# A change to a kernel

A Trainium2 kernel in raw Bass. Each change is traced through the code before it is run; then its result is given, and at the end why.

## The inputs

From the reference program:

~~~python
D_MODEL = 1024
BATCH = 1
SEQ = 512
DEPTH = 1
N_ATTN_HEADS = 8
HEAD_DIM = 64
ATTN_WIDTH = N_ATTN_HEADS * HEAD_DIM
N_CONV_GROUPS = 8
CONV_GROUP_DIM = 64
CONV_WIDTH = N_CONV_GROUPS * CONV_GROUP_DIM
CONV_KSIZE = 3
D_FF = 2816
Q_BLOCK = 128
N_SUBLAYERS = 3
N_MOD = 3
EPS = 1e-6
FFN_RES_WEIGHT = 0.5
MIX_IN_WIDTH = 3 * CONV_WIDTH + 3 * ATTN_WIDTH + 2 * D_MODEL
CHUNK = 64
PLE_DIM = 256
GMLP_GROUPS = 8
GMLP_GROUP_DIM = 128
GMLP_WIDTH = GMLP_GROUPS * GMLP_GROUP_DIM
GMLP_BLOCK = 128
FOX_HEADS = 16
FOX_HEAD_DIM = 64
FOX_WIDTH = FOX_HEADS * FOX_HEAD_DIM
CONV_WIDTH_2 = 3
N_BRANCH = 2
IN_COLS = 2 * GMLP_WIDTH + 3 * FOX_WIDTH + FOX_HEADS + N_BRANCH * D_MODEL
_drawn_inputs = setup_inputs
def setup_inputs(seed=0):
    out = dict(first_inputs(seed))
    for name, value in second_inputs(seed + 1).items():
        if name != "x":
            out[name + "_2"] = value
    return out
def setup_inputs(seed=0):
    import zlib
    import numpy as np
    out = dict(_drawn_inputs(seed))
    spreads = {}
    factors = {'norm1_g': 8.0,
     'norm2_g': 6.278,
     'b_merge': 8.0,
     'norm3_g': 45.82,
     'norm_mix_g_2': 4.313,
     'gmlp_ln_g_2': 8.0,
     'gmlp_ln_b_2': 8.0,
     'norm_ffn_g_2': 12.215,
     'conv_b_2': 12.459,
     'norm_ple_g_2': 200.0,
     'norm_final_g_2': 22.534,
     'gmlp_b_s_2': 3.014,
     'p_2': 8.0,
     'w_ple_2': 8.0,
     'w_ple_gate_2': 8.0}
    for name, (base, spread) in spreads.items():
        noise = np.random.default_rng([zlib.crc32(name.encode()), seed]).standard_normal(out[name].shape)
        drawn = base * np.exp(spread * noise) if base else spread * noise
        out[name] = __import__('jax').numpy.asarray(drawn.astype(out[name].dtype))
    for name, factor in factors.items():
        out[name] = (out[name] * factor).astype(out[name].dtype)
    return out
~~~

## The kernel

This version passes the check below. Parts that the changes do not touch are left out, as marked.

~~~python
from contextlib import ExitStack
import numpy as np
from concourse import mybir
ACT = mybir.ActivationFunctionType
ALU = mybir.AluOpType
F32 = mybir.dt.float32
F32R = mybir.dt.float32r
BF16 = mybir.dt.bfloat16
P = 128
T = 512
D = 1024
ND = D // P
NFF = 22
HALF = NFF // 2
NB = T // P
EPS = 1e-6
# ... lines 17 to 22 stand in the diff
for _name, _n in (
    ("norm1_g", 8), ("norm2_g", 8), ("norm3_g", 8), ("final_g", 8),
    ("norm_mix_g_2", 8), ("norm_ffn_g_2", 8), ("norm_ple_g_2", 8), ("norm_final_g_2", 8),
    ("gmlp_ln_g_2", 8), ("b_ada", 72), ("b_merge", 16), ("conv_w", 12), ("conv_w_2", 132),
    ("conv_b_2", 44),
# ... lines 28 to 37 left out
class Queue:
# ... lines 39 to 42 left out
    def wait(self, *tokens):
        for sem, value in tokens:
            if self.seen.get(id(sem), 0) < value:
                self.seen[id(sem)] = value
                self.prog.append((None, sem.handle, value))
    def do(self, fn, sig=True):
        if not sig:
            self.prog.append((fn, None, 0))
            return None
        self.prog.append((fn, self.sem.handle, 1))
        return self.sem.bump(1)
    def dma(self, fn, sem):
        self.prog.append((fn, sem.handle, 16))
        return sem.bump(16)
# ... lines 57 to 66 left out
        self.name, self.hi, self.lo = name, hi, lo
        self.tok_h, self.tok_l, self.slot = tok_h, tok_l, slot
class Pair:
    def __init__(self, hi, lo, n):
        self.hi, self.lo = hi, lo
        self.tok_h = [[None, None] for _ in range(n)]
        self.tok_l = [[None, None] for _ in range(n)]
    def set(self, k, th, tl):
        self.tok_h[k] = [th, th]
        self.tok_l[k] = [tl, tl]
# ... lines 77 to 83 left out
HALVES = (slice(0, T // 2), slice(T // 2, T))
def block_kernel(nc, io):
# ... lines 86 to 89 left out
    def semaphore(name):
        return Sem(ctx.enter_context(nc.semaphore(name)))
    at = 0
    hres = sb("hres", [P, ND, T], F32, at); at += 16 * KB
    u_hi = sb("u_hi", [P, ND, T], F32R, at); at += 16 * KB
    u_lo = sb("u_lo", [P, ND, T], F32R, at); at += 16 * KB
    w_raw = [sb(f"w_raw{i}", [P, 1024], F32, at + 4 * KB * i) for i in range(N_RAW)]; at += 4 * KB * N_RAW
# ... lines 97 to 109 left out
    gmul = const("gmul_t", [P, 3 * ND], F32)
# ... lines 111 to 116 left out
    negone = const("negone_t", [P, P], F32)
    negtri_r = const("negtri_r", [P, P], F32R)
    negone_r = const("negone_r", [P, P], F32R)
    ones = const("ones_t", [P, 1], F32)
    one_row = const("one_row", [1, P], F32)
    eps = const("eps_t", [P, 1], F32)
    eps2 = const("eps2_t", [P, 1], F32)
    rt = const("rt_t", [P, NB], F32)
    inv = const("inv_t", [P, NB], F32)
    rt2 = const("rt2_t", [P, NB], F32)
    inv2 = const("inv2_t", [P, NB], F32)
    b_f = const("b_f_t", [16, 1], F32)
# ... lines 129 to 135 left out
    cact = const("cact_t", [P, D], F32)
    arena = (cat + 63) // 64 * 64
    assert base + arena + 86 * KB <= nc.sbuf_usable_end, base + arena + 86 * KB - nc.sbuf_usable_end
    def ar(name, shape, dt, kb):
        return sb(name, shape, dt, arena + int(kb * KB))
    sq = [ar(f"sq{i}", [P, T], F32, 64 + 2 * i) for i in range(2)]
    sq2 = [ar(f"sqb{i}", [P, T], F32, 76 + 2 * i) for i in range(2)]
# ... lines 143 to 154 stand in the diff
    ff_a = [ar(f"ff_a{i}", [P, T], F32, 50 + 2 * i) for i in range(3)]
    ff_c = [ar(f"ff_c{i}", [P, T], F32, 56 + 2 * i) for i in range(3)]
    q_a = ar("q_a", [P, 4, T], F32, 0)
    k_a = ar("k_a", [P, 4, T], F32, 8)
    v_a = ar("v_a", [P, NB, T], F32, 16)
# ... lines 160 to 186 left out
    e_t = ar("e_t", [P, ND, P], F32, 16)
    ws = ar("ws", [P, ND, P], F32, 20)
# ... lines 189 to 198 left out
    ple = ar("ple", [P, ND, T], F32, 44)
    sg_t = [ar(f"sg_t{i}", [P, T], F32, 60 + 2 * i) for i in range(2)]
    out_t = ar("out_t", [P, ND, T], F32, 0)
    bank = [ctx.enter_context(nc.psum_tensor(f"bank{i}", [P, T], F32)) for i in range(8)]
    bank_free = [[] for _ in range(8)]
    ncs = nc.dram_tensor("ncs_scratch", [16, T], F32, kind="Internal").ap()
    ple_d = nc.dram_tensor("ple_scratch", [P, ND, T], F32, kind="Internal").ap()
    e_d = nc.dram_tensor("e_scratch", [P, ND, P], F32, kind="Internal").ap()
    sp = Queue(None)
    pe = Queue(semaphore("s_pe"))
    act = Queue(semaphore("s_act"))
    dve = Queue(semaphore("s_dve"))
    pool = Queue(semaphore("s_pool"))
    def mm(out, lhsT, rhs, start, stop, sig=False):
        return pe.do(lambda e: e.matmul(out, lhsT, rhs, start=start, stop=stop, skip_group_check=True), sig)
    def tr(out, in_, sig=False):
        return pe.do(lambda e: e.transpose(out, in_, ident[:, :]), sig)
    def actv(out, in_, func, **kw):
        return act.do(lambda e: e.activation(out, in_, func, **kw))
    def tt(out, a, b, op, q=dve):
        return q.do(lambda e: e.tensor_tensor(out, a, b, op))
    def stt(out, a, s, b, op0, op1):
        return dve.do(lambda e: e.scalar_tensor_tensor(out, a, s, b, op0, op1))
    def ts(out, a, s1, s2, op0, op1=None):
        if op1 is None:
            return dve.do(lambda e: e.tensor_scalar(out, a, s1, s2, op0=op0))
        return dve.do(lambda e: e.tensor_scalar(out, a, s1, s2, op0=op0, op1=op1))
    def recip(out, a):
        return dve.do(lambda e: e.reciprocal(out, a))
    def fill(q, ap, value):
        return q.do(lambda e: e.memset(ap, value))
    def copy(out, a):
        return dve.do(lambda e: e.tensor_copy(out, a))
    def table(i):
        act.do(lambda e: e.add_instruction(mybir.InstLoadActFuncSet(
            name=nc.get_next_instruction_name(), engine=mybir.EngineType.Activation, ins=[], outs=[],
            act_func_set_id=i)), sig=False)
    def f32(ap):
        return ap.bitcast(F32)
# ... lines 238 to 252 stand in the diff
    mod_tok = {}
    def weight(name, src, n=1024):
        stream.append(("w", name, src, n))
    def ada(col):
        stream.append(("a", col, io["w_ada"][col], D))
    def load_next():
        i = st["load"]
# ... lines 260 to 290 stand in the diff
    def pump():
        while st["prep"] < len(stream) and st["prep"] != st["hold"]:
            if stream[st["prep"]][0] == "w" and split_free[st["split"] % N_SPLIT] is None:
                return
            prep_next()
    def take(name):
        if st["take"] >= len(ready):
            pump()
        t = ready[st["take"]]
        st["take"] += 1
        assert t.name == name, (t.name, name)
        return t
    def release(tile, tok):
        split_free[tile.slot] = [tok]
    class Banks:
        def __init__(self, ids):
            self.ids, self.i = ids, 0
        def next(self):
            b = self.ids[self.i % len(self.ids)]
            self.i += 1
            return b
    def open_bank(b):
        pe.wait(*bank_free[b])
        bank_free[b] = None
    def one(b, piece, part, rhs, half, start, stop):
        kc, tile, col = piece
        c = FULL if half is None else HALVES[half]
        w = (tile.lo if part == 1 else tile.hi)[:, col:col + P]
        x = (rhs.lo if part == 2 else rhs.hi)[:, kc, c]
        toks = (rhs.tok_l if part == 2 else rhs.tok_h)[kc]
        pe.wait(tile.tok_l if part == 1 else tile.tok_h)
        pe.wait(*(toks if half is None else toks[half:half + 1]))
        return mm(bank[b][:, c], w, x, start, stop, sig=stop)
    def single(b, pieces, rhs, half=None, tail=0):
        open_bank(b)
        cut = len(pieces) - tail
        order = [(p, part) for part in (0, 1, 2) for p in pieces[:cut]]
# ... lines 328 to 330 left out
    class Outer:
        def __init__(self, outs, rhs):
            self.outs, self.rhs = outs, rhs
            for b, _ in outs:
                open_bank(b)
        def chunk(self, k, half=None):
            toks = []
            for b, pieces in self.outs:
                for part in (0, 2, 1):
                    start = k == 0 and part == 0 and half != 1
                    stop = k == len(pieces) - 1 and part == 1
                    t = one(b, pieces[k], part, self.rhs, half, start, stop)
                toks.append(t)
            self.toks = toks
# ... lines 345 to 349 left out
    def chunks(tile, n=ND, col=0):
        return [(k, tile, col + P * k) for k in range(n)]
# ... lines 352 to 360 left out
    def natural(names, lhs, banks, evac):
        bs = [banks.next() for _ in range(NB)]
        for b in bs:
            open_bank(b)
        toks = [None] * NB
        for j, name in enumerate(names):
            tile = take(name)
            for x in range(2):
                k = 2 * j + x
                for i, b in enumerate(bs):
                    for part in (0, 2, 1):
# ... lines 372 to 376 left out
                        t = mm(bank[b][:, :], a, w, k == 0 and part == 0, k == 2 * len(names) - 1 and part == 1,
                               sig=end)
                        if end:
                            toks[i] = t
# ... lines 381 to 383 left out
        for i, (b, tok) in enumerate(zip(bs, toks)):
            evac(i, b, tok)
    def drain(gen):
        for _ in gen:
            pass
    def weave(main, steps, per, skip=0):
        due = float(skip)
        alive = True
        for s in [[]] + steps:
            for f in s:
                f()
            while alive and due >= 1:
                due -= 1
                try:
                    next(main)
                except StopIteration:
                    alive = False
            due += per
        drain(main)
    h_tok = [[None, None] for _ in range(ND)]
    ssq_last = [[None, None], [None, None]]
# ... lines 405 to 411 stand in the diff
        for x in range(2 if fold else 1):
            kw = {"scale": vec("final_g", d)} if x else {}
            if d == 0:
                act.wait(*ssq_free[x])
                t = actv(ssq[x][:, c], hres[:, d, c], ACT.Square, **kw)
                ssq_last[x] = [t, t]
                continue
            s = d % 2
            dst = (sq, sq2)[x][s][:, c]
            for h in hs:
# ... lines 422 to 429 stand in the diff
            else:
                for h in hs:
                    last_sq[x][h] = t
    def sums(half, fold=False):
        out = bank[6 + half]
        open_bank(6 + half)
        pe.wait(set_tok)
        first = True
        groups = [[(ssq[0], ones, 0)], [(sq[1], ones, 0)]]
        if fold:
            groups[0] += [(ssq[1], ones, 2), (ssq[0], eps, 2)]
            groups[1] += [(sq2[1], ones, 2), (sq[1], eps, 2)]
        for late, group in enumerate(groups):
            for x in range(2 if fold else 1):
                pe.wait((last_sq if late else ssq_last)[x][half])
            for i in range(2):
                c = 256 * half + P * i
                for tile, w, col in group:
                    end = late == 1 and i == 1 and (tile, w, col) == group[-1]
                    t = mm(out[:, 256 + col + i:257 + col + i], tile[:, c:c + P], w[:, :], first, bool(late), sig=end)
                    first = False
        for x in range(2 if fold else 1):
            sq_free[x][1][half] = [t]
            ssq_free[x] = [t]
        return t
    def inverse(half, tok, fold=False):
        b = 6 + half
        c = slice(2 * half, 2 * half + 2)
        act.wait(tok)
        t2 = None
        if fold:
            t = actv(rt2[:, c], bank[b][:, 258:260], ACT.Sqrt, scale=1.0 / D, bias=eps2[:, :])
            dve.wait(t)
            t2 = recip(inv2[:, c], rt2[:, c])
        t = actv(rt[:, c], bank[b][:, 256:258], ACT.Sqrt, scale=1.0 / D, bias=eps[:, :])
        dve.wait(t)
        t = recip(inv[:, c], rt[:, c])
        return t2 if fold else t, t
    def spread(half, col, toks, start):
        b = 6 + half
        pe.wait(id_tok, *toks)
        for i in range(2):
            w = col[:, 2 * half + i:2 * half + i + 1].to_broadcast([P, P])
            t = mm(bank[b][:, P * i:P * (i + 1)], w, ident[:, :], start and i == 0, True, sig=i == 1)
        return t
    class Normed:
# ... lines 476 to 486 left out
        def high(self, d):
            c, s = HALVES[self.half], d % 4
            dve.wait(self.inv_tok, h_tok[d][self.half], *u0_free[s])
            x = u0[s][:, :]
            self.tx = stt(x, hres[:, d, c], self.gain(d), bank[6 + self.half][:, 0:256], ALU.mult, ALU.mult)
            act.wait(self.tx, *self.free)
            dst = self.u.hi[:, d, c]
# ... lines 494 to 500 left out
        def low(self, d):
            c, s = HALVES[self.half], d % 4
            x, hi = u0[s][:, :], f32(self.u.hi[:, d, c])
            dve.wait(self.u.tok_h[d][self.half], *self.free)
# ... lines 505 to 512 left out
    def last_halves(last, rhs, banks, evac, fold=False):
        table(SQRT)
        for d, pieces, _ in last:
# ... lines 516 to 541 left out
    def boundary(last, rhs, banks, evac, gain, shift, names, fold=False):
# ... lines 543 to 546 left out
        for d, b, tok in ends:
            evac(d, b, tok, 1)
        tiles = [take(x) for x in names]
        bs = [banks.next() for _ in tiles]
# ... lines 551 to 567 left out
        for t, tok in zip(tiles, p.toks):
# ... lines 569 to 575 left out
    def swiglu(m, bg, tg, bu, tu, s):
        act.wait(tg, *s_free[s])
        t1 = actv(ff_s[s][:, :], bank[bg][:, :], ACT.Silu)
        bank_free[bg] = [t1]
        dve.wait(t1, tu, *a_free[s])
        t2 = tt(ff_a[s][:, :], ff_s[s][:, :], bank[bu][:, :], ALU.mult)
        bank_free[bu] = [t2]
        s_free[s] = [t2]
        return t2
    def conv_into(dst, b, tok, m):
# ... lines 586 to 588 left out
        for k in (1, 0):
            n = 2 - k
            dve.wait(t)
            t = stt(dst[:, n:T], bank[b][:, 0:T - n], w[k], dst[:, n:T], ALU.mult, ALU.add)
        bank_free[b] = [t]
        return t
    def convglu(m, bg, tg, bu, tu, s):
        act.wait(*s_free[s])
        t1 = conv_into(ff_s[s][:, :], bg, tg, m)
        act.wait(*c_free[s])
        t2 = conv_into(ff_c[s][:, :], bu, tu, NFF + m)
# ... lines 600 to 602 left out
        t2 = tt(ff_a[s][:, :], ff_s[s][:, :], ff_c[s][:, :], ALU.mult)
        s_free[s] = c_free[s] = [t2]
        return t2
    def ffn_tiles(tag, w_gu, w_dn, first=0, between=lambda: None):
        for h in range(2):
            for m in range(HALF * h, HALF * (h + 1)):
                if m >= first:
                    weight(f"{tag}g{m}", io[w_gu][m])
                    weight(f"{tag}u{m}", io[w_gu][NFF + m])
                between()
            for d in range(ND):
# ... lines 614 to 620 stand in the diff
                m = HALF * h + i
                b2, t2 = list(bs[2 * m:2 * m + 2]), list(toks[2 * m:2 * m + 2])
                for x in "gu"[len(b2):]:
                    t = take(f"{tag}{x}{m}")
                    b = banks.next()
                    tok = finish(single(b, chunks(t), u))
                    release(t, tok)
                    b2.append(b)
                    t2.append(tok)
                s = m % 3
                t = glue(m, b2[0], t2[0], b2[1], t2[1], s)
                th, tl = split_to(act_hi[:, i, :], act_lo[:, i, :], ff_a[s][:, :], t, act_free[0])
# ... lines 633 to 639 stand in the diff
                pieces = [(k, ta, P * k) for k in range(6)] + [(6 + k, tb, P * k) for k in range(5)]
                if h == 1 and d == ND - 1:
                    return [(d, pieces, (ta, tb))], a
                b = banks.next()
                tok = finish(single(b, pieces, a, tail=1 if d == 0 else 0))
                release(ta, tok)
                release(tb, tok)
                evac(h, d, b, tok)
                if h == 0 or d < ND - 2:
                    pump()
            act_free[0] = (tok,)
    def last_dense(names, rhs, banks, evac):
        tiles = [take(x) for x in names[:3]]
        bs = [banks.next() for _ in tiles]
        p = Outer([(b, chunks(t)) for b, t in zip(bs, tiles)], rhs)
        for k in range(ND):
            p.chunk(k)
        for i, (b, t, tok) in enumerate(zip(bs, tiles, p.toks)):
            release(t, tok)
            evac(i, b, tok)
        pump()
        drain(dense([(i, names[i]) for i in range(3, 6)], rhs, banks, evac))
        tiles = [take(x) for x in names[6:]]
        return [(6 + i, chunks(t), (t,)) for i, t in enumerate(tiles)]
    def residual(d, b, tok, half, col=None):
        c = FULL if half is None else HALVES[half]
        dve.wait(tok, *(h_tok[d] if half is None else h_tok[d][half:half + 1]))
        if col is None:
            t = tt(hres[:, d, c], bank[b][:, c], hres[:, d, c], ALU.add)
        else:
            t = stt(hres[:, d, c], bank[b][:, c], col, hres[:, d, c], ALU.mult, ALU.add)
        bank_free[b] = [t]
        for h in ((0, 1) if half is None else (half,)):
            h_tok[d][h] = t
    def mod_col(s, n, d):
        return (3 * s + n) * ND + d
    first_cols = [mod_col(0, n, d) for d in range(ND) for n in (0, 1)]
    ada_left = [mod_col(s, n, d) for s, n in ((0, 2), (1, 0), (1, 1), (1, 2), (2, 0), (2, 1), (2, 2))
                for d in range(ND)]
    def some_ada():
        if ada_left:
            ada(ada_left.pop(0))
    weight("pt", io["pt"])
# ... lines 683 to 698 stand in the diff
    for k in range(4):
        weight(f"mv{k}", io["w_mix_v"][k])
    for c in range(4):
        for j in (8 + c, 4 + c, c):
            weight(f"m{j}", io["w_mix"][j])
            some_ada()
    for j in range(24, 32):
        weight(f"m{j}", io["w_mix"][j])
        some_ada()
    for j in range(4):
        weight(f"co{j}", io["w_co"][j])
    for j in range(4):
        weight(f"ao{j}", io["w_ao"][j])
    for j in range(32, 40):
        weight(f"m{j}", io["w_mix"][j])
    for j in range(ND):
        weight(f"wo{j}", io["w_o1"][j])
    assert not ada_left
    ffn_tiles("2", "w_gu_2", "w_dn_2")
    for j in range(16, 20):
        weight(f"n{j}", io["w_in"][j])
    for x in range(2):
        for k in range(4):
            weight(f"nz{x}{k}", io["w_in_z"][x, k])
# ... lines 723 to 733 left out
    for j in range(8):
        weight(f"ng{j}", io["w_in_g"][j])
    for j in range(8):
        weight(f"ba{j}", io["w_ba"][j])
    for j in range(8):
        weight(f"bb{j}", io["w_bb"][j])
    for j in range(8, 16):
        weight(f"ng{j}", io["w_in_g"][j])
    for j in range(8):
        weight(f"xo{j}", io["w_o2"][j])
    ffn_tiles("3", "w_gu_3", "w_dn_3")
    for j in range(8):
        weight(f"pg{j}", io["w_pg"][j])
    in_sems = []
    def load(q, dst, src, *waits):
        q.wait(*waits)
        s = semaphore(f"s_in{len(in_sems)}")
        in_sems.append(s)
        return q.dma(lambda e: e.dma_start(dst, src), s)
    c_tok = load(act, cact[:, :], io["c"].to_broadcast([P, D]))
    vec_tok = load(act, vecs[:, :], io["vecs"])
    id_tok = load(act, ident[:, :], io["ident"])
    load_next()
    load_next()
    for i in range(4):
# ... lines 759 to 779 stand in the diff
    pool.wait(t)
    mask_tok = pool.do(lambda e: e.affine_select(mask_b[:, :], mask_b[:, :], [[-1, P]], ALU.is_ge, 1e30,
                                                 base=0, channel_multiplier=1))
    t = fill(pool, mask1_b[:, :], 0.0)
    pool.wait(t)
    mask1_tok = pool.do(lambda e: e.affine_select(mask1_b[:, :], mask1_b[:, :], [[1, P]], ALU.is_gt, -1e30,
                                                  base=0, channel_multiplier=-1))
    act.wait(set_tok, c_tok)
    c_tok = actv(cact[:, :], cact[:, :], ACT.Silu)
    dve.wait(vec_tok, c_tok)
    act.wait(vec_tok)
# ... lines 791 to 799 stand in the diff
    ple_tok = []
    def embed(d):
        b = banks.next()
        w = wt[d // 4]
        tok = finish(single(b, chunks(w, 2, 256 * (d % 4)), pt))
        if d % 4 == 3:
# ... lines 806 to 857 stand in the diff
        dve.wait(mod_tok[c])
        return stt(dst, mod[:, c:c + 1], 1.0, vec(f"norm{s + 1}_g", d), ALU.add, ALU.mult)
    def gains(s):
        for d in range(ND):
            t = gain_of(s, d)
        dve.wait(t)
        return lambda d: gmul[:, ND * s + d:ND * s + d + 1]
    def shifts(s):
        def one(d):
            c = mod_col(s, 0, d)
            act.wait(mod_tok[c])
            dve.wait(mod_tok[c])
            return mod[:, c:c + 1]
        return one
# ... lines 872 to 910 stand in the diff
        for t, tok in zip(tiles, p.toks):
            release(t, tok)
        toks += p.toks
    def gate_half(s, x):
        c = mod_col(s, 2, 0)
        for d in range(ND):
            dve.wait(mod_tok[c + d])
        t = ts(gres[:, ND * x:ND * (x + 1)], mod[:, c:c + ND], 0.5, None, ALU.mult)
        dve.wait(t)
    def ff_evac(s, x, fold=False):
        def evac(h, d, b, tok, half=None):
            if h == 0 and d == 0:
                gate_half(s, x)
            residual(d, b, tok, half, gres[:, ND * x + d:ND * x + d + 1])
# ... lines 925 to 934 stand in the diff
        act.wait(tok)
        q_tok[i] = actv(q_a[:, i, :], bank[b][:, :], ACT.Copy, scale=0.125)
        bank_free[b] = [q_tok[i]]
    def evac_k(i, b, tok):
        act.wait(tok)
        k_tok[i] = actv(k_a[:, i, :], bank[b][:, :], ACT.Copy)
        bank_free[b] = [k_tok[i]]
    for i in range(4):
        evac_q(i, bs[i], toks[i])
    drain(dense([(j - 16, f"m{j}") for j in range(16, 20)], u, banks, evac_k))
    def evac_rows(dst, toks):
        def evac(i, b, tok):
            src = bank[b][:, :].rearrange("p (g c) -> p g c", c=P)
            if i % 2 == 0:
                act.wait(tok)
                t = actv(dst(i), src, ACT.Copy)
            else:
                dve.wait(tok)
                t = copy(dst(i), src)
            toks[i] = t
            bank_free[b] = [t]
        return evac
# ... lines 957 to 962 left out
    def evac_conv(i, b, tok):
# ... lines 964 to 978 left out
        else:
# ... lines 980 to 982 left out
            th, tl = split_to(yc_hi[:, c, :], yc_lo[:, c, :], cv_y[:, :], t)
# ... lines 984 to 989 left out
        bank_free[b] = [g_tok[i]]
    banks = Banks([0, 1, 2, 3])
    A0, A1, A2, AO = 4, 5, 6, 7
    COL = {0: (A0, 0, 0), 1: (A1, 0, 512), 3: (A1, 384, 896), 2: (A2, 0, 1024)}
# ... lines 994 to 996 left out
    def scores1(h):
# ... lines 998 to 1027 left out
        for o, w, toks in ((512, 512, (z[1], z[3])), (1024, 512, (z[2], z["s"])), (0, 512, (z[0],))):
            dve.wait(*toks)
            act.wait(*toks, *hd["p_free"])
            th = actv(sp_hi[:, o:o + w], x[:, o:o + w], ACT.Copy)
            dve.wait(th, *hd["p_free"])
            tl = tt(sp_lo[:, o:o + w], x[:, o:o + w], f32(sp_hi[:, o:o + w]), ALU.subtract)
            hd["sp"][o] = (th, tl)
        hd["s3"] = z[3]
    def sticks(h):
        x = sb_t[h % 2]
        pe.wait(cst_tok, mask1_tok, set_tok)
        def minus(b, to, w, o, m):
            for part in (0, 1):
                pe.wait(hd["sp"][o // 512 * 512][part])
# ... lines 1042 to 1048 left out
        for j in (1, 3, 2):
            b, col, _ = COL[j]
# ... lines 1051 to 1056 left out
        toks = {}
# ... lines 1058 to 1064 left out
    def mix1(h):
# ... lines 1066 to 1075 left out
        if r:
            th, tl = split_to(oa_hi[:, c, :], oa_lo[:, c, :], bank[AO][:, :], t)
# ... lines 1078 to 1088 left out
    banks = Banks([0, 1, 2, 3, 4, 5, 6, 7])
# ... lines 1090 to 1106 left out
        bank_free[b] = [m_tok[d]]
# ... lines 1108 to 1111 left out
        bank_free[b] = [y_tok[d]]
    def merging(gate, bias, y, m, merged):
        def evac(d, b, tok):
# ... lines 1115 to 1122 left out
            th, tl = split_to(merged.hi[:, d, :], merged.lo[:, d, :], gate[s][:, :], t)
# ... lines 1124 to 1135 left out
    banks = Banks([0, 1, 2, 3, 4, 5])
    for d in range(ND):
        dve.wait(mod_tok[mod_col(1, 2, d)])
    def evac_wo(d, b, tok, half=None):
        residual(d, b, tok, half, mod[:, mod_col(1, 2, d):mod_col(1, 2, d) + 1])
        stat(d, half)
    last = last_dense([f"wo{j}" for j in range(ND)], merged, banks, evac_wo)
    u, bs, toks = boundary(last, merged, banks, evac_wo, gains(2), shifts(2), ["2g0", "2u0", "2g1", "2u1"])
    evac, evac_h = ff_evac(2, 1, fold=True)
    last, a = ffn("2", u, bs, toks, banks, swiglu, evac)
# ... lines 1146 to 1148 left out
    u, bs, toks = boundary(last, a, banks, evac_h, lambda d: gfold[:, d:d + 1], None,
# ... lines 1150 to 1162 left out
    def evac_qb(x):
        def evac(i, b, tok):
# ... lines 1165 to 1168 left out
    def evac_kb(x):
        def evac(i, b, tok):
# ... lines 1171 to 1177 left out
    def evac_zv(x):
        def evac(i, b, tok):
# ... lines 1180 to 1213 left out
    act.wait(t, bf_tok)
    t = actv(f_x[:, :], bank[b][0:16, :], ACT.Identity, bias=b_f[:, :])
    bank_free[b] = [t]
# ... lines 1217 to 1229 left out
    sp.wait(t)
    s_ncs = semaphore("s_ncs")
    ncs_tok = sp.dma(lambda e: e.dma_start(ncs, f_c[:, :]), s_ncs)
# ... lines 1233 to 1237 left out
    banks = Banks([0, 1, 2, 3])
    S_B, T_B, O_B = (4, 5), 6, 7
    c_sem = [semaphore(f"s_cum{i}") for i in range(2)]
# ... lines 1241 to 1243 left out
    def load_cum(h):
        s = h % 2
        sp.wait(ncs_tok, *fx["c_free"][s])
        cum_tok[h] = sp.dma(lambda e: e.dma_start(at_c[s][:, :], ncs[h:h + 1, :].to_broadcast([P, T])), c_sem[s])
    def fox_scores(x, n):
# ... lines 1249 to 1263 left out
        src, cum = bank[b][:, 0:w], at_c[h % 2][:, 0:w]
        t = dve.do(lambda e: e.tensor_tensor_reduce(pt, src, cum, 1.0, 3e38, ALU.add, ALU.min, mcol))
        bank_free[b] = [t]
# ... lines 1267 to 1270 left out
    def fox_turn(x, n):
# ... lines 1272 to 1277 left out
        dst = at_pt[x][i][:, :, :]
        src = bank[T_B][:, 0:P * (i + 1)].rearrange("p (j c) -> p j c", c=P)
# ... lines 1280 to 1282 left out
        bank_free[T_B] = [t]
        fx["t", x, n] = t
    def fox_mix(x, n):
# ... lines 1286 to 1291 left out
        for j in range(i + 1):
            pe.wait(vb_tok[x][j])
            t = mm(o, at_pt[x][i][:, j, :], v_b[x][:, j, 64 * hh:64 * hh + 64], first and j == 0, j == i,
                   sig=j == i)
        fx["t_free"][i] = [t]
        if n % 8 == 7:
# ... lines 1298 to 1301 left out
            dst = at_o[:, :, :].rearrange("p i (h c) -> p (i h) c", c=64)
            src = bank[O_B][:, :].rearrange("p (g c) -> p g c", c=64)
            fx["o", x, c] = tt(dst, src, rinv[:, :].unsqueeze(2).to_broadcast([P, 8, 64]), ALU.mult)
            bank_free[O_B] = [fx["o", x, c]]
    def fox_out(x, c):
# ... lines 1307 to 1311 left out
        th, tl = split_to(ob_hi[x][:, c, :], ob_lo[x][:, c, :], bank[T_B][:, :], t)
        ob[x].set(c, th, tl)
        bank_free[T_B] = [tl]
    def fox_steps(x):
        out = []
        for n in range(32 + 5):
            s = []
            if 2 <= n < 34:
                s.append(lambda n=n: fox_turn(x, n - 2))
            if n < 32:
                s.append(lambda n=n: fox_scores(x, n))
            if 4 <= n < 36:
                s.append(lambda n=n: fox_mix(x, n - 4))
            if n >= 12 and (n - 12) % 8 == 0:
                s.append(lambda n=n: fox_out(x, (n - 12) // 8))
            out.append(s)
        return out
    table(LOG_EXP)
# ... lines 1330 to 1336 left out
    zu_tok = [None] * ND
    def evac_zu(i, b, tok):
        act.wait(tok)
        zu_tok[i] = actv(zu[:, i, :], bank[b][:, :], ACT.Copy)
        bank_free[b] = [zu_tok[i]]
# ... lines 1342 to 1348 stand in the diff
    for g in range(ND):
        act.wait(zu_tok[g])
        zu_tok[g] = actv(zu[:, g, :], zu[:, g, :], ACT.Gelu_apprx_tanh)
    ga = Pair(ga_hi, ga_lo, ND)
    gate_tok = [None] * ND
    tmp_free = [[], [], []]
    def evac_gate2(i, b, tok):
        act.wait(tok, *(gating_end if i >= 4 else ()))
        gate_tok[i] = actv(m2[i // 4][:, i % 4, :], bank[b][:, :], ACT.Sigmoid)
        bank_free[b] = [gate_tok[i]]
    banks8 = Banks([4, 5, 6, 7])
    gating_end = []
    def gating(g):
        b = banks8.next()
        open_bank(b)
        for i in range(NB):
            pe.wait(xh_tok[i], ws_tok)
            t = mm(bank[b][:, P * i:P * (i + 1)], zv[:, g, i, :], ws[:, g, :], i == 0, True, sig=i == NB - 1)
        s = g % 3
        dst = tmp2[s][:, :].rearrange("p (i c) -> p i c", c=P)
        src = bank[b][:, :].rearrange("p (i c) -> p i c", c=P)
        ex = e_t[:, g, :].unsqueeze(1).to_broadcast([P, NB, P])
        dve.wait(t, e_tok, *tmp_free[s])
        t2 = stt(dst, src, vec("gmlp_ln_g_2", g), ex, ALU.mult, ALU.add)
        bank_free[b] = [t2]
# ... lines 1374 to 1376 left out
        th, tl = split_to(ga_hi[:, g, :], ga_lo[:, g, :], tmp2[s][:, :], t2, [t])
# ... lines 1378 to 1381 left out
    banks = Banks([0, 1, 2, 3, 4, 5])
# ... lines 1383 to 1387 left out
        bank_free[b] = [m_tok[d]]
# ... lines 1389 to 1395 left out
        bank_free[b] = [y_tok[d]]
# ... lines 1397 to 1401 left out
    def evac_xo(d, b, tok, half=None):
        residual(d, b, tok, half)
        stat(d, half)
    last = last_dense([f"xo{j}" for j in range(8)], merged, banks, evac_xo)
    u, bs, toks = boundary(last, merged, banks, evac_xo, lambda d: vec("norm_ffn_g_2", d), None,
                           ["3g0", "3u0", "3g1", "3u1"])
    def evac_ff3(h, d, b, tok, half=None):
# ... lines 1409 to 1411 left out
    last, a = ffn("3", u, bs, toks, banks, convglu, evac_ff3)
    ple_tok = load(sp, ple[:, :, :], ple_d, ple_st, *a.tok_h[HALF - 1], *a.tok_l[HALF - 1])
    u, bs, toks = boundary(last, a, banks, lambda d, b, tok, half: evac_ff3(1, d, b, tok, half),
                           lambda d: vec("norm_ple_g_2", d), None, ["pg0", "pg1", "pg2", "pg3"])
    sg_free = [[], []]
    def evac_pg(d, b, tok, half=None):
        s = d % 2
        c = FULL if half is None else HALVES[half]
        hs = (0, 1) if half is None else (half,)
# ... lines 1421 to 1423 left out
        bank_free[b] = [t]
        dve.wait(t, ple_tok)
        t = tt(x, x, ple[:, d, c], ALU.mult)
        dve.wait(t, *[h_tok[d][h] for h in hs])
        t = tt(hres[:, d, c], hres[:, d, c], x, ALU.add)
        sg_free[s] = [t]
        for h in hs:
            h_tok[d][h] = t
        stat(d, half)
    for i in range(4):
        evac_pg(i, bs[i], toks[i])
    drain(dense([(j, f"pg{j}") for j in range(4, 6)], u, banks, evac_pg))
    tiles = [take("pg6"), take("pg7")]
    last = [(6 + i, chunks(t), (t,)) for i, t in enumerate(tiles)]
    it, ends = last_halves(last, u, banks, evac_pg)
    o_tok = []
    def store(half, it):
        c = HALVES[half]
        dve.wait(it)
        for d in range(ND):
            dve.wait(h_tok[d][half])
            t = stt(out_t[:, d, c], hres[:, d, c], vec("norm_final_g_2", d), bank[6 + half][:, 0:256],
                    ALU.mult, ALU.mult)
            if d % 2:
                o_tok.append(load(sp, io["out"][:, d - 1:d + 1, c], out_t[:, d - 1:d + 1, c], t))
    for d, b, tok in ends:
        evac_pg(d, b, tok, 1)
    t = sums(1)
    it2, _ = inverse(1, t)
# ... lines 1453 to 1459 stand in the diff
            sp.run(e)
        @block.tensor
        def _(e):
            pe.run(e)
        @block.vector
        def _(e):
            dve.run(e)
        @block.scalar
        def _(e):
            act.run(e)
        @block.gpsimd
        def _(e):
            pool.run(e)
def _layout(i):
    def tiles(w):
# ... lines 1475 to 1497 left out
        "w_gu_1": tiles(i["ffn1_w_gu"][0]),
# ... lines 1499 to 1525 left out
    io = {k: nc.dram_tensor(f"in_{k}_dram", s, F32, kind="ExternalInput").ap() for k, s in shapes.items()}
# ... lines 1527 to 1536 left out
~~~

## The check

Each version is built for the chip and then run in the instruction-level simulator with its race detector on. The run must end, and the outputs must be finite and agree with the reference within bounds. A version can fail by a data race, a semaphore race, a deadlock, NaN or inf, wrong values, a read of memory that it has not written, or a refusal by the build. The simulator fills memory that was never written with NaN and refuses most reads of bytes that still belong to an earlier tile.

## Change 1, to the kernel above

~~~diff
--- before.py
+++ after.py
@@ -17,6 +17,7 @@
 KB = 1024
 SQRT, LOG_EXP = 3, 6
 N_RAW = 4
+N_MORE = 4
 N_SPLIT = 6
 VEC = {}
 NVEC = 0
@@ -143,12 +144,14 @@
     ssq = [ar("ssq0", [P, T], F32, 68), ar("ssq1", [P, T], F32, 74)]
     u0 = [ar(f"u0_{i}", [P, T // 2], F32, 70 + i) for i in range(4)]
     u0_full = [ar(f"u0f_{i}", [P, T], F32, 70 + 2 * i) for i in range(2)]
-    xn = ar("xn", [P, ND, T], F32, 0)
-    ws_s = ar("ws_s", [P, ND, P], F32, 16)
-    lnb = ar("lnb", [P, D], F32, 20)
-    bs_row = ar("bs_row", [1, D], F32, 24)
-    e_s = ar("e_s", [P, ND, P], F32, 28)
-    negtri = ar("negtri_s", [P, P], F32, 32)
+    sq4 = sq + sq2
+    inv_s = ar("inv_s", [P, T], F32, 74)
+    ws_s = ar("ws_s", [P, ND, P], F32, 80)
+    lnb = ar("lnb", [P, D], F32, 56)
+    bs_row = ar("bs_row", [1, D], F32, 60)
+    e_s = ar("e_s", [P, ND, P], F32, 64)
+    negtri = ar("negtri_s", [P, P], F32, 84)
+    raw_more = [ar(f"raw_m{i}", [P, 1024], F32, 4 * i) for i in range(N_MORE)]
     act_hi = ar("act_hi", [P, HALF, T], F32R, 0)
     act_lo = ar("act_lo", [P, HALF, T], F32R, 22)
     ff_s = [ar(f"ff_s{i}", [P, T], F32, 44 + 2 * i) for i in range(3)]
@@ -238,15 +241,20 @@
     def vec(name, i):
         c = VEC[name] + i
         return vecs[:, c:c + 1]
-    def split_to(hi, lo, src, tok, free=()):
+    def split_to(hi, lo, src, tok, free=(), q=dve):
         act.wait(tok, *free)
         th = actv(hi, src, ACT.Copy)
-        dve.wait(tok, th)
-        tl = tt(lo, src, f32(hi), ALU.subtract)
+        q.wait(tok, th)
+        tl = tt(lo, src, f32(hi), ALU.subtract, q)
         return th, tl
     stream = []
-    raw_sem = [semaphore(f"s_raw{i}") for i in range(N_RAW)]
+    raw_sem = [semaphore(f"s_raw{i}") for i in range(N_RAW + N_MORE)]
     raw_free = [[] for _ in range(N_RAW)]
+    def raw_slot(i):
+        if i < N_MORE:
+            return raw_more[i], (raw_sem[N_RAW + i], 16), []
+        i -= N_MORE
+        return w_raw[i % N_RAW], (raw_sem[i % N_RAW], 16 * (i // N_RAW + 1)), raw_free[i % N_RAW]
     split_free = [[] for _ in range(N_SPLIT)]
     st = {"load": 0, "prep": 0, "split": 0, "take": 0, "hold": 0}
     ready = []
@@ -260,31 +268,30 @@
         if i >= len(stream):
             return
         _, _, src, n = stream[i]
-        s = i % N_RAW
-        sp.wait(*raw_free[s])
-        dst = w_raw[s][:, 0:n]
-        sp.dma(lambda e: e.dma_start(dst, src), raw_sem[s])
+        raw, tok, free = raw_slot(i)
+        sp.wait(*free)
+        dst = raw[:, 0:n]
+        sp.dma(lambda e: e.dma_start(dst, src), tok[0])
         st["load"] += 1
-    def prep_next():
+    def prep_next(q=dve):
         i = st["prep"]
         kind, name, _, n = stream[i]
-        s = i % N_RAW
-        tok = (raw_sem[s], 16 * (i // N_RAW + 1))
-        raw = w_raw[s][:, 0:n]
+        raw, tok, free = raw_slot(i)
+        raw = raw[:, 0:n]
         if kind == "a":
             dve.wait(tok)
             c = VEC["b_ada"] + name
             bias, dst = vecs[:, c:c + 1], mod[:, name:name + 1]
             t = dve.do(lambda e: e.tensor_tensor_reduce(raw, raw, cact[:, :], 1.0, bias, ALU.mult, ALU.add, dst))
             mod_tok[name] = t
-            raw_free[s] = [t]
+            free[:] = [t]
         else:
             k = st["split"] % N_SPLIT
             st["split"] += 1
             hi, lo = w_hi[k][:, 0:n], w_lo[k][:, 0:n]
-            th, tl = split_to(hi, lo, raw, tok, split_free[k])
+            th, tl = split_to(hi, lo, raw, tok, split_free[k], q)
             split_free[k] = None
-            raw_free[s] = [tl]
+            free[:] = [tl]
             ready.append(Tile(name, hi, lo, th, tl, k))
         st["prep"] += 1
         load_next()
@@ -405,7 +412,7 @@
     last_sq = [[None, None], [None, None]]
     sq_free = [[[[], []], [[], []]], [[[], []], [[], []]]]
     ssq_free = [[], []]
-    def stat(d, half=None, fold=False, adder=pool):
+    def stat(d, half=None, fold=False):
         hs = (0, 1) if half is None else (half,)
         c = FULL if half is None else HALVES[half]
         act.wait(*[h_tok[d][h] for h in hs])
@@ -422,8 +429,8 @@
                 act.wait(*sq_free[x][s][h])
             t = actv(dst, hres[:, d, c], ACT.Square, **kw)
             if d < ND - 1:
-                adder.wait(t, *[ssq_last[x][h] for h in hs])
-                t = tt(ssq[x][:, c], ssq[x][:, c], dst, ALU.add, q=adder)
+                pool.wait(t, *[ssq_last[x][h] for h in hs])
+                t = tt(ssq[x][:, c], ssq[x][:, c], dst, ALU.add, q=pool)
                 for h in hs:
                     ssq_last[x][h] = t
                     sq_free[x][s][h] = [t]
@@ -614,7 +621,7 @@
                 weight(f"{tag}d{h}{d}a", io[w_dn][d, h, :, 0:768], 768)
                 weight(f"{tag}d{h}{d}b", io[w_dn][d, h, :, 768:1408], 640)
                 between()
-    def ffn(tag, u, bs, toks, banks, glue, evac):
+    def ffn(tag, u, bs, toks, banks, glue, evac, also=lambda: None):
         for h in range(2):
             a = Pair(act_hi, act_lo, HALF)
             for i in range(HALF):
@@ -633,7 +640,9 @@
                 a.set(i, th, tl)
                 a_free[s] = [th, tl]
                 pump()
-            if h == 1:
+            if h == 0:
+                also()
+            else:
                 u_free[:] = [[t2[1]], [t2[1]]]
             for d in range(ND):
                 ta, tb = take(f"{tag}d{h}{d}a"), take(f"{tag}d{h}{d}b")
@@ -683,16 +692,12 @@
     weight("ple0", io["w_ple"][0])
     weight("ple1", io["w_ple"][1])
     st["hold"] = len(stream)
-    ada(first_cols[0])
-    ada(first_cols[1])
-    for x in ("g0", "u0", "g1", None, "u1", "g2", "u2"):
-        if x:
-            weight("1" + x, io["w_gu_1"][(NFF if x[0] == "u" else 0) + int(x[1])])
-        else:
-            ada(first_cols[2])
-            ada(first_cols[3])
-    for c in first_cols[4:]:
+    first_outs = ("g0", "u0", "g1", "u1", "g2", "u2")
+    for i, c in enumerate(first_cols):
         ada(c)
+        if i in (1, 3, 5):
+            for x in first_outs[i - 1:i + 1]:
+                weight("1" + x, io["w_gu_1"][(NFF if x[0] == "u" else 0) + int(x[1])])
     ffn_tiles("1", "w_gu_1", "w_dn_1", first=3, between=some_ada)
     for j in range(12, 20):
         weight(f"m{j}", io["w_mix"][j])
@@ -759,21 +764,13 @@
         t = load(sp, hres[:, 2 * i:2 * i + 2, :], io["xt"][:, 2 * i:2 * i + 2, :])
         h_tok[2 * i] = [t, t]
         h_tok[2 * i + 1] = [t, t]
-    load_next()
-    ws_tok = load(sp, ws_s[:, :, :], io["ws"])
-    lnb_tok = load(sp, lnb[:, :], io["ln_b"].to_broadcast([P, D]))
-    bs_tok = load(sp, bs_row[:, :], io["b_s"])
-    load_next()
-    ntri_tok = load(sp, negtri[:, :], io["negtri"])
-    bf_tok = load(sp, b_f[:, :], io["b_f"])
+    for i in range(2, N_RAW + N_MORE):
+        load_next()
     fill(dve, ones[:, :], 1.0)
     fill(dve, one_row[:, :], 1.0)
     fill(dve, negone[:, :], -1.0)
     fill(dve, eps2[:, :], EPS * EPS)
     set_tok = fill(dve, eps[:, :], EPS)
-    pool.wait(ntri_tok, set_tok)
-    for o, i in ((negtri_r, negtri), (negone_r, negone)):
-        pool.do(lambda e, o=o, i=i: e.tensor_copy(o[:, :], i[:, :]))
     pool.wait(id_tok)
     cst_tok = pool.do(lambda e: e.tensor_copy(ident_b[:, :], ident[:, :]))
     t = fill(pool, mask_b[:, :], 0.0)
@@ -791,9 +788,6 @@
     banks = Banks([0, 1, 2, 3, 4, 5])
     tp = take("pt")
     wt = [take("ple0"), take("ple1")]
-    for d in range(ND):
-        for h in (None,) if d < ND - 1 else (0, 1):
-            stat(d, h, adder=dve)
     pt = Pair(tp.hi.rearrange("p (k t) -> p k t", t=T), tp.lo.rearrange("p (k t) -> p k t", t=T), 2)
     for k in range(2):
         pt.set(k, tp.tok_h, tp.tok_l)
@@ -806,52 +800,33 @@
             release(w, tok)
         if d == ND - 1:
             release(tp, tok)
-        q = dve if d % 2 else act
-        q.wait(tok)
-        t = copy(ple[:, d, :], bank[b][:, :]) if d % 2 else actv(ple[:, d, :], bank[b][:, :], ACT.Copy)
+        act.wait(tok)
+        t = actv(ple[:, d, :], bank[b][:, :], ACT.Copy)
         bank_free[b] = [t]
         ple_tok.append(t)
-    def constant(x):
-        b = banks.next()
-        open_bank(b)
-        pe.wait(ws_tok, lnb_tok, bs_tok, set_tok)
-        for i in range(4):
-            g = 4 * x + i
-            o = bank[b][:, P * i:P * (i + 1)]
-            mm(o, lnb[:, P * g:P * (g + 1)], ws_s[:, g, :], i == 0, False)
-            t = mm(o, one_row[:, :], bs_row[:, P * g:P * (g + 1)], False, True, sig=i == 3)
-        act.wait(t)
-        t = actv(e_s[:, 4 * x:4 * x + 4, :], bank[b][:, :].rearrange("p (g c) -> p g c", c=P), ACT.Copy)
-        bank_free[b] = [t]
-        return t
-    for d in range(4):
-        embed(d)
-    its = []
-    for h in range(2):
-        t, _ = inverse(h, sums(h))
-        its.append(t)
-    its = [spread(h, inv, [its[h]], False) for h in range(2)]
-    xn_tok = []
-    dve.wait(*its)
+    open_bank(6)
+    pe.wait(set_tok)
+    sq4_free = [[] for _ in sq4]
     for d in range(ND):
-        for h in range(2):
-            c = HALVES[h]
-            dve.wait(h_tok[d][h])
-            t = tt(xn[:, d, c], hres[:, d, c], bank[6 + h][:, 0:256], ALU.mult)
-            bank_free[6 + h] = [t]
-        xn_tok.append(t)
-    dve.wait(ws_tok)
-    ws_tok = fill(dve, ws_s[64:128, :, 0:64], 0.0)
+        x = sq4[d % 4]
+        act.wait(*h_tok[d], *sq4_free[d % 4])
+        t = actv(x[:, :], hres[:, d, :], ACT.Square)
+        pe.wait(t)
+        t = mm(bank[6][:, :], negone[:, :], x[:, :], d == 0, d == ND - 1, sig=True)
+        sq4_free[d % 4] = [t]
+        if d % 2:
+            embed(d // 2)
+    act.wait(t)
+    table(SQRT)
+    t = actv(inv_s[:, :], bank[6][:, :], ACT.Sqrt, scale=-1.0 / D, bias=eps[:, :])
+    bank_free[6] = [t]
+    dve.wait(t)
+    inv_tok = recip(inv_s[:, :], inv_s[:, :])
     for d in range(4, 8):
         embed(d)
-    constant(0)
-    e_tok = constant(1)
     pool.wait(*ple_tok)
     s_ple = semaphore("s_ple")
     ple_st = pool.dma(lambda e: e.dma_start(ple_d, ple[:, :, :]), s_ple)
-    pool.wait(e_tok)
-    s_e = semaphore("s_e")
-    e_st = pool.dma(lambda e: e.dma_start(e_d, e_s[:, :, :]), s_e)
     def gain_of(s, d):
         dst = gmul[:, ND * s + d:ND * s + d + 1]
         c = mod_col(s, 1, d)
@@ -872,39 +847,39 @@
     u = Pair(u_hi, u_lo, ND)
     uf = [[], []]
     bs, groups = [], []
-    def first_chunk(d):
-        while mod_col(0, 1, d) not in mod_tok:
-            prep_next()
+    def first_high(d):
         tg = gain_of(0, d)
         x = u0_full[d % 2][:, :]
-        act.wait(tg, xn_tok[d], *uf[d % 2])
-        tx = actv(x, xn[:, d, :], ACT.Identity, scale=gmul[:, d:d + 1], bias=shifts(0)(d))
+        dve.wait(tg, inv_tok, *h_tok[d], *uf[d % 2])
+        tx = stt(x, hres[:, d, :], gmul[:, d:d + 1], inv_s[:, :], ALU.mult, ALU.mult)
         act.wait(tx)
-        th = actv(u_hi[:, d, :], x, ACT.Copy)
-        return tx, th
-    def group(names):
-        for _ in names:
-            prep_next()
-        tiles = [take("1" + x) for x in names]
-        b = [banks.next() for _ in tiles]
-        bs.extend(b)
-        groups.append((Outer([(i, chunks(t)) for i, t in zip(b, tiles)], u), tiles))
-    ahead = first_chunk(0)
-    group(("g0", "u0", "g1"))
+        return tx, actv(u_hi[:, d, :], x, ACT.Identity, bias=shifts(0)(d))
+    def first_low(d, tx, th):
+        dve.wait(tx, th)
+        tl = stt(u_lo[:, d, :], u0_full[d % 2][:, :], shifts(0)(d), f32(u_hi[:, d, :]), ALU.add, ALU.subtract)
+        u.set(d, th, tl)
+        uf[d % 2] = [tl]
     for d in range(ND + 2):
         if d < ND:
-            tx, th = ahead
-            if d < ND - 1:
-                ahead = first_chunk(d + 1)
-            dve.wait(tx, th)
-            tl = tt(u_lo[:, d, :], u0_full[d % 2][:, :], f32(u_hi[:, d, :]), ALU.subtract)
-            u.set(d, th, tl)
-            uf[d % 2] = [tl]
-            groups[0][0].chunk(d)
-        if d == 0:
-            group(("u1", "g2", "u2"))
-        if d >= 2:
-            groups[1][0].chunk(d - 2)
+            prep_next()
+            if d:
+                first_low(d - 1, *ahead)
+            prep_next()
+            ahead = first_high(d)
+        elif d == ND:
+            first_low(ND - 1, *ahead)
+        if d < 3:
+            names = first_outs[2 * d:2 * d + 2]
+            for _ in names:
+                prep_next(pool)
+            tiles = [take("1" + x) for x in names]
+            b = [banks.next() for _ in tiles]
+            bs.extend(b)
+            groups.append((Outer([(i, chunks(t)) for i, t in zip(b, tiles)], u), tiles))
+        for g, (p, tiles) in enumerate(groups):
+            if 0 <= d - 1 - g < ND:
+                p.chunk(d - 1 - g)
+    groups[2][0].chunk(ND - 1)
     st["hold"] = -1
     toks = []
     for p, tiles in groups:
@@ -925,10 +900,41 @@
             if h == 1:
                 stat(d, half, fold)
         return evac, lambda d, b, tok, half: evac(1, d, b, tok, half)
-    act.wait(ple_st, e_st)
-    dve.wait(ple_st, e_st)
+    ws_tok = load(sp, ws_s[:, :, :], io["ws"])
+    lnb_tok = load(sp, lnb[:, :], io["ln_b"].to_broadcast([P, D]), ple_st)
+    bs_tok = load(sp, bs_row[:, :], io["b_s"], ple_st)
+    ntri_tok = load(sp, negtri[:, :], io["negtri"])
+    bf_tok = load(sp, b_f[:, :], io["b_f"])
+    pool.wait(ntri_tok, set_tok)
+    for o, i in ((negtri_r, negtri), (negone_r, negone)):
+        pool.do(lambda e, o=o, i=i: e.tensor_copy(o[:, :], i[:, :]))
+    def constant(x):
+        b = 6 + x
+        open_bank(b)
+        pe.wait(ws_tok, lnb_tok, bs_tok, set_tok)
+        for i in range(4):
+            g = 4 * x + i
+            o = bank[b][:, P * i:P * (i + 1)]
+            mm(o, lnb[:, P * g:P * (g + 1)], ws_s[:, g, :], i == 0, False)
+            t = mm(o, one_row[:, :], bs_row[:, P * g:P * (g + 1)], False, True, sig=i == 3)
+        act.wait(t)
+        t = actv(e_s[:, 4 * x:4 * x + 4, :], bank[b][:, :].rearrange("p (g c) -> p g c", c=P), ACT.Copy)
+        bank_free[b] = [t]
+        return t
+    e_st = []
+    def constants():
+        nonlocal ws_tok
+        dve.wait(ws_tok)
+        ws_tok = fill(dve, ws_s[64:128, :, 0:64], 0.0)
+        constant(0)
+        pool.wait(constant(1))
+        s_e = semaphore("s_e")
+        e_st.append(pool.dma(lambda e: e.dma_start(e_d, e_s[:, :, :]), s_e))
+        act.wait(*e_st)
+    act.wait(ple_st)
+    dve.wait(ple_st)
     evac, evac_h = ff_evac(0, 0)
-    last, a = ffn("1", u, bs, toks, banks, swiglu, evac)
+    last, a = ffn("1", u, bs, toks, banks, swiglu, evac, constants)
     u, bs, toks = boundary(last, a, banks, evac_h, gains(1), shifts(1), [f"m{j}" for j in range(12, 16)])
     q_tok, k_tok = [None] * 4, [None] * 4
     def evac_q(i, b, tok):
@@ -1342,7 +1348,7 @@
     weave(dense([(j, f"n{j}") for j in range(7)], u, banks, evac_zu), fox_steps(1), 7 * 24 / 37)
     drain(dense([(7, "n7")], u, banks, evac_zu))
     sp.wait(bank_free[T_B][0])
-    e_tok = load(sp, e_t[:, :, :], e_d, e_st)
+    e_tok = load(sp, e_t[:, :, :], e_d, *e_st)
     ws_tok = load(sp, ws[:, :, :], io["ws"])
     dve.wait(ws_tok)
     ws_tok = fill(dve, ws[64:128, :, 0:64], 0.0)
@@ -1453,7 +1459,7 @@
     it2 = spread(1, inv, [it2], False)
     store(0, it)
     store(1, it2)
-    sp.wait(ncs_tok, ple_st, e_st, *o_tok)
+    sp.wait(ncs_tok, ple_st, *e_st, *o_tok)
     with nc.Block() as block:
         @block.sync
         def _(e):
~~~

### Trace

1. Hunks in order.
 - Constants: adds `N_MORE = 4`.
 - Arena: drops `xn`. Adds `sq4`, `inv_s` (74-76 KB) and `raw_more` (0-16 KB). Moves `ws_s` to 80, `lnb` to 56, `bs_row` to 60, `e_s` to 64 and `negtri` to 84.
 - `split_to` gains `q`. `raw_sem` grows to 8 entries. `raw_slot(i)` picks buffer, token and free list.
 - `load_next` and `prep_next` use `raw_slot`.
 - `stat` loses `adder`. `ffn` gains `also`.
 - The first stream is re-ordered in pairs through `first_outs`.
 - The start-up issues eight loads. The constant loads move later.
 - The first norm uses bank 6, `negone` and `inv_s`. The stat, spread and `xn` path goes.
 - The first chunks are rebuilt as `first_high`, `first_low` and three groups.
 - `constant` moves to banks 6 and 7 inside `constants()`, called from `ffn`. `e_st` becomes a list.

2. Stream order. `first_cols` alternates n = 0, 1 per d. The stream is pt(0), ple0(1), ple1(2), c0(3), c1(4), g0(5), u0(6), c2(7), c3(8), g1(9), u1(10), c4(11), c5(12), g2(13), u2(14), c6(15), and on. The main loop preps two columns, then two weights while `d < 3`. Trip 0 consumes 3-6, trip 1 consumes 7-10, trip 2 consumes 11-14 and trip 3 consumes c6 and c7. Names and kinds agree with `take`.

3. Raw slots by number. `raw_slot(i)` gives `raw_more[i]` for i = 0..3, with token (`raw_sem[4+i]`, 16). For i >= 4 it gives `w_raw[(i-4) % 4]` with value 16*((i-4)//4+1). So items 4, 8, 12 share `w_raw[0]` at values 16, 32, 48. Items 5, 9, 13 share `w_raw[1]`.

4. How many loads are ahead? Two `load_next()` calls stand before the `hres` loads, and `for i in range(2, N_RAW + N_MORE)` adds six. That fills items 0..7: four in `raw_more`, four in `w_raw`. Each `prep_next` ends with `st["prep"] += 1` and `load_next()`. So the prep of item i records the load of item i+8.
 - Prep 0 (pt) runs from `take("pt")` through `pump`. It records load 8, and `raw_slot(8)` is `w_raw[0]`, whose present content is item 4, column c1.
 - The free list there is `raw_free[0]`. It is filled only by `free[:] = [t]` when item 4 is prepped, and only item 0 has been prepped. Item 0's own `free` is a fresh `[]` that nobody reads again.

5. Is `sp.wait(*free)` able to see the later fill? The star unpacks at the call, and `Queue.wait` appends entries at once. With `[]` it appends nothing, so no wait is attached to the DMA of item 8.

6. Does anything else on the SP queue hold item 8 back? SP holds the pt and ple0 loads, the `hres` loads, loads 2..7, then load 8. The `load(act, ...)` calls go to ACT, and the moved constant loads come after. None of the printed SP entries before load 8 waits: the earlier loads have empty lists and `load(sp, hres...)` passes no tokens. Load 8 is therefore issued behind load 7 straight away.

7. What it meets. Load 4 and load 8 both write `w_raw[0][:, 0:1024]`, and no semaphore wait stands between them. The Trainium skill, on DMA engines, states that two DMAs through the same queue are not ordered in their writes and that only the completion semaphore orders them. This is a write-write race at issue.
 - DVE reads `raw` for c1 in `tensor_tensor_reduce` and writes it in place after `dve.wait((raw_sem[0], 16))`. The write of load 8 is not ordered against that either.
 - Preps 1 and 2 add loads 9 and 10 over items 5 and 6 (g0, u0), also with empty lists.

8. A middle trip. Prep 4 sets `raw_free[0] = [t4]` and then records load 12 into `w_raw[0]`. It waits for t4, the reader of item 4, but the occupant is item 8, which is prepped four later. So item i is always loaded after the prep of item i-8 while its slot belongs to item i-4. The lag lasts to the end of the stream; the first four `raw_more` slots are never refilled, so nothing absorbs it.

9. Semaphore side. Loads 4 and 8 both add to `raw_sem[0]` while in flight. The wait at 16 can be met by parts of both; the same skill page warns of exactly two DMAs sharing one semaphore. This is a second fault from the same cause. The values used for c1 could also be those of c3.

10. Does `act_hi` at 0 KB overwrite live `raw_more`? Its readers are ACT and DVE, for items 0..3. ACT writes `act_hi` after `act.wait(tok, ...)` on a `swiglu` result from DVE, later on that queue than those readers. Ordered.

11. `q=pool` in `split_to`: the operands are `raw`, `hi` and `lo`, all in SBUF, so GpSimd may run it. The token is on Pool's semaphore, and `free[:] = [tl]` carries it. The engine choice is legal.

12. Split slots: pt, ple0 and ple1 take 0-2, g0, u0 and g1 take 3-5, u1, g2 and u2 return to 0-2. Releases of slots 0-2 come in the eight `embed` calls, all recorded before the main loop, so `split_free[k]` is not None.

13. Banks: eight embeds use 0..5, 0, 1; the six outputs then take 2, 3, 4, 5, 0, 1, each opened after the ACT copy of its embed. Bank 6 takes eight accumulating matmuls of -1 times squares. `scale=-1.0 / D` restores the sign before `Sqrt`, so the argument is positive. `bank_free[6]` is set from ACT, and `constant(0)` opens bank 6 on it.

14. Moved constants. `lnb` (56-60 KB) overlaps the tail of `ple` (44-60) and its load waits `ple_st`. `bs_row` waits the same. `e_s` (64-68) covers `sq0` and `sq1`; PE's last reads of them precede the matmul that `act.wait(t)` awaits in `constant`. The later `stat` writes follow `act.wait(*e_st)`. `negtri` ends at 84.5 KB and `ws_s` at 84 KB, below 86.

15. Norm rows. `first_high(d)` writes `u0_full[d % 2]` after `uf`, set by `first_low(d-2)`. `first_low` waits both `tx` and `th`. The shift is added on both sides of the subtraction, so hi + lo gives x + shift. At d = 8 the last `first_low` runs, group indexes run to `d-1-g`, and the closing call gives group 2 chunk 7. Every group gets chunks 0..7.

16. Weighing. The overwritten `w_raw` slots are certain: the loads of items 8, 9 and 10 carry no wait at all, and the write of load 8 meets that of load 4 in `w_raw[0]`. The first thing met is two unordered writes to the same SBUF bytes. The shared semaphore and wrong column and weight values follow from it. The forecast is that the race detector stops the run on a data race, with a semaphore race on `raw_sem[0]` the nearest alternative.

Verdict before the run: it fails with a data race (chance of passing: 4 in 100).

### Result

The version failed with a data race.

~~~text
RaceCondition: Single-core race (core 0)
WRITE(w_raw0_52) without proper synchronization with prior op WRITE(w_raw0_52) that updates s_raw0 to 16, but this WRITE only waited on s_raw0 >= 0. Both are SDMA packets (numbered per (queue, engine) ring, over the whole run, in the order their producers registered them): prior is packets on HWDGE queue of SP (qSPDynamicHW) engines 0,1,2,3,4,5,6,7,8,9,10,11,12,13,14,15 (#8 on engine 0); current is packets on HWDGE queue of SP (qSPDynamicHW) engines 0,1,2,3,4,5,6,7,8,9,10,11,12,13,14,15 (#12 on engine 0): same ring (engine 0), but no packet from #8 up to (not including) #12 carries DMB or WB,  [cut]
Prior Instruction I-210 :  SP DMACopy out=[dt.float32@w_raw0_52_set:[[1024, 128], [1, 1024]]] in=[dt.float32@in_w_ada_dram_set+1048576:[[1024, 128], [1, 1024]]] queue=qSPDynamicHW mode=Copy oob_is_err=True cce_op=AluOpType.bypass single_packet=False ant_dge_precooked=True  update:S[s_raw0]+=16
Current Instruction I-214 :  SP DMACopy out=[dt.float32@w_raw0_52_set:[[1024, 128], [1, 1024]]] in=[dt.float32@in_w_ada_dram_set+1179648:[[1024, 128], [1, 1024]]] queue=qSPDynamicHW mode=Copy oob_is_err=True cce_op=AluOpType.bypass single_packet=False ant_dge_precooked=True  update:S[s_raw0]+=16
~~~

## Trying a fix

Steps 4 to 8 found this: prior I-210 is item 4 (c1), current I-214 is item 8 (c3), both into w_raw0 with s_raw0, waited at 0. The message is cut after "DMB or WB,". Load j from 8 on must follow prep j-4.

~~~diff
--- before.py
+++ after.py
@@ -266,5 +266,5 @@
     def load_next():
         i = st["load"]
-        if i >= len(stream):
+        if i >= len(stream) or i >= N_RAW + max(N_MORE, st["prep"]):
             return
         _, _, src, n = stream[i]
~~~

Preps 0 to 3 now record no load. Prep 4 raises st["prep"] to 5 and records load 8 after raw_free[0] holds its token, and every later load follows its occupant's reader. Each semaphore has one load in flight. All eight start-up loads stay, and no space is added. negtri_r, now copied after cst_tok, seems covered by later Pool tokens that sums makes PE await. Arena reuse in left-out lines remains the risk. Chance of passing: 81 in 100.

The patched version passed the check.

The pass bears out the cause: with load 8 held until prep 4 has filled `raw_free[0]`, no race is reported, though the patched version was not run on a chip. The patch cures the fault and keeps all eight start-up loads and the four extra slots. It gives up only the loads after preps 0 to 3, whose `w_raw` slots are still in use; the freed `raw_more` slots are not refilled, so from prep 4 on the loads run four items ahead, as before the change. The run did not test the cover for `negtri_r` alone. The printed code shows no other place to mend.

## Why change 1 failed

The Trainium skill's page on DMA engines gives the rule: two DMAs through the same engine are not ordered in their writes, and only the completion semaphore orders them. A chip could therefore mix c1 with c3 (not run).

Before the change, four slots and four loads ahead protected these lines: prep of item i freed exactly the slot that load i+4 took.

The trace in hindsight. The forecast was right, by the real cause. Steps 4 to 6 decided it: the eight loads ahead, the empty `raw_free[0]`, and `Queue.wait` unpacking at the call. Steps 7 and 16 list loads 9 and 10 beside load 8. Load 11, issued by the prep of item 3 with `raw_free[3]` empty, also carries no wait.

The second fault, in step 9, is two loads in flight on `raw_sem[0]`. The patched version lacks it, since load 8 waits for the prep of item 4, which waited for 16. For the simulator only, the pass also agrees with steps 10 to 15 on the moved constants, banks and norm, though no run tested those hunks alone.

To carry over. When a prefetch ring gains extra one-shot slots, recount, for the first few loads and for one in the middle, which item's consumer frees the slot about to be refilled, and whether that consumer's token is already in the free list when the wait is recorded.
